# A change to a kernel

A Trainium2 kernel in Tile. Each change is traced through the code before it is run; then its result is given, and at the end why.

## The inputs

From the reference program:

~~~python
D_MODEL = 2048
BATCH = 1
SEQ = 512
DEPTH = 1
N_META = 16
CHUNK = 128
PAD = CHUNK - N_META
A_HEADS = 8
A_DK = 64
A_DV = 2 * A_DK
Q_W = A_HEADS * 2 * A_DK
V_W = A_HEADS * A_DV
D_SSM = D_MODEL
S_HEADDIM = 64
S_HEADS = D_SSM // S_HEADDIM
S_GROUPS = 4
S_HPG = S_HEADS // S_GROUPS
S_STATE = 128
S_CONV = 4
CONV_DIM = D_SSM + 2 * S_GROUPS * S_STATE
SPLIT_SIZES = [Q_W, Q_W, V_W, V_W, D_SSM, CONV_DIM, S_HEADS, D_MODEL, D_MODEL]
P_IN = sum(SPLIT_SIZES)
SPLIT_IDX = [int(v) for v in np.cumsum(SPLIT_SIZES)[:-1]]
EPS = 1e-6
NEG = -1e30
kernel_name = 'hybrid_diffattn_ssd_gated_merge'
_first_inputs = setup_inputs
_narrow_inputs = setup_inputs
~~~

The reference program's inputs, by name, type and shape:

~~~text
x: float32 [1, 512, 2048]
meta: float32 [16, 2048]
norm_g: float32 [1, 2048]
w_in: float32 [1, 2048, 13344]
conv_w: float32 [1, 4, 3072]
conv_b: float32 [1, 3072]
dt_bias: float32 [1, 32]
a_log: float32 [1, 32]
d_skip: float32 [1, 32]
ssm_norm_g: float32 [1, 2048]
lam_q1: float32 [1, 64]
lam_k1: float32 [1, 64]
lam_q2: float32 [1, 64]
lam_k2: float32 [1, 64]
subln_g: float32 [1, 128]
w_br_attn: float32 [1, 1024, 2048]
w_br_ssm: float32 [1, 2048, 2048]
w_out: float32 [1, 2048, 2048]
final_g: float32 [2048]
~~~

## The kernel

This version passes the check below. Parts that the changes do not touch are left out, as marked.

~~~python
from contextlib import ExitStack
import numpy as np
import concourse.bass as bass
import concourse.tile as tile
from concourse import mybir
from concourse._compat import with_exitstack
from concourse.masks import make_identity
F32 = mybir.dt.float32
F32R = mybir.dt.float32r
AF = mybir.ActivationFunctionType
ALU = mybir.AluOpType
PSUM = bass.MemoryType.PSUM
DRAM = bass.MemoryType.DRAM
P = 128
D = 2048
S = 512
M = 16
L = S + M
HL = L // 2
KT = D // P
NT = S // P
OUT = (KT, P, S)
EPS = 1e-6
NH = 8
NG = 4
# ... lines 26 to 32 stand in the diff
ORDER_FIRST = ("P1", "P2")
ORDER_REST = ("P6", "P7", "P4", "P3", "P5")
ORDER_LAST = ("P1", "P2", "P6", "P7", "P4", "P3", "P5")
K_IN = (list(range(8)), list(range(8, 16)))
K_ATT = ([0, 2, 4, 6], [1, 3, 5, 7])
K_OUT = (list(range(0, KT, 2)), list(range(1, KT, 2)))
K_SSM = ([4 * g + j for g in range(NG) for j in range(2)], [4 * g + 2 + j for g in range(NG) for j in range(2)])
def plan():
    def gate(name, i):
        return (name, i, "S", "in", [({"ma": C_MA, "ms": C_MS, "z": C_Z}[name] + 256 * i, 256)])
# ... lines 43 to 45 left out
    for h in range(NH):
        jobs.append(("kv", h, "S", "in", [(C_K + P * h, P), (C_V + P * h, P)]))
        jobs.append(("qg", h, "S", "in", [(C_Q + P * h, P), (C_G + P * h, P)]))
    jobs += [gate("ma", i) for i in range(2, MA_FIRST)]
    for g in range(NG):
        jobs.append(("bc", g, "S", "in", [(C_B + P * g, P), (C_C + P * g, P)]))
    for j in range(8):
        jobs.append(("xs", j, "S", "in", [(C_X + 256 * j, 256)]))
# ... lines 54 to 60 stand in the diff
    for i in range(8):
        jobs.append(("ys", i, "S", "ssm", [(256 * i, 256)]))
    for i in range(8):
        jobs.append(("out", i, "F" if i == 0 else "S", "out", [(256 * i, 256)]))
    return jobs
def halves(mat):
    return {"in": K_IN, "att": K_ATT, "ssm": K_SSM, "out": K_OUT}[mat]
def pack_weights(mats):
    out = []
    for _, _, form, mat, cols in plan():
# ... lines 71 to 73 left out
        if form in "SA":
# ... lines 75 to 79 left out
            out.append(w.reshape(P, -1, 1024).transpose(1, 0, 2))
# ... lines 81 to 100 left out
def block_kernel(ctx, tc, t_in, out):
    nc = tc.nc
    act, dve, pool, pe, sp = (nc.scalar, nc.vector, nc.gpsimd, InOrder(tc, nc.tensor), nc.sync)
    wd = t_in["w_all"]
    jobs = plan()
    const = ctx.enter_context(tc.tile_pool(name="const", bufs=1))
    wp = ctx.enter_context(tc.tile_pool(name="wp", bufs=1))
    xb = ctx.enter_context(tc.tile_pool(name="xb", bufs=1))
    dram = ctx.enter_context(tc.tile_pool(name="dram", bufs=1, space=DRAM))
    pss = ctx.enter_context(tc.tile_pool(name="pss", bufs=1, space=PSUM))
    def side_ps():
        return pss.tile([P, 512], F32, tag="s", bufs=4, name="s_ps")
    def dense_ps():
        return psd.tile([P, 512], F32, tag="d", bufs=ps_bufs, name="d_ps")
    d_ths = dram.tile([KT, P, S], F32, name="d_ths")
# ... lines 116 to 119 left out
    d_acs = dram.tile([32, S], F32, name="d_acs")
    d_dt = dram.tile([32, L], F32, name="d_dt")
# ... lines 122 to 125 left out
    for _, _, form, mat, _ in jobs:
# ... lines 127 to 142 left out
    def split(src, n=512):
        h = wp.tile([P, 512], F32R, tag="wh", bufs=5, name="wh")
        l = wp.tile([P, 512], F32R, tag="wl", bufs=5, name="wl")
        act.activation(h[:, :n], src, AF.Copy)
        dve.tensor_tensor(l[:, :n], src, h[:, :n].bitcast(F32), ALU.subtract)
        return h, l
    def padd(dst, a, b):
        pool.tensor_tensor(dst, a, b, ALU.add)
    def psub(dst, a, b):
        pool.tensor_tensor(dst, a, b, ALU.subtract)
    def vsub(dst, a, b):
        dve.tensor_tensor(dst, a, b, ALU.subtract)
    def vadd(dst, a, b):
        dve.tensor_tensor(dst, a, b, ALU.add)
    def pmul(dst, a, b):
        pool.tensor_tensor(dst, a, b, ALU.mult)
    tasks, active = [], []
    pace = {"space": 3, "since": 1 << 30, "max": 3, "steps": 1}
    def run_side():
        pace["since"] += 1
        if tasks and len(active) < pace["max"] and pace["since"] >= pace["space"]:
            active.append(tasks.pop(0))
            pace["since"] = 0
        for g in list(active):
            if next(g, 0) is not None:
                active.remove(g)
    def drain():
# ... lines 170 to 175 stand in the diff
        mat = jobs[ji][3]
# ... lines 177 to 182 stand in the diff
        def ahead(b, u):
            return wt[tiles_of[first][("A11", "A12").index(b)]][:, u * 512:(u + 1) * 512]
        def sums(p, u):
            us = slice(u * 512, (u + 1) * 512)
            pump()
            if p == "P6":
                if u == 0:
                    parity[0] ^= 1
                    for i in range(2):
                        st[("S1", "S2")[i]] = wp.tile([P, 1024], F32, tag=("S", "So")[i ^ parity[0]], bufs=1, name="S")
# ... lines 193 to 198 left out
        def prep(p, u, block=block):
# ... lines 200 to 203 left out
            if u == nu - 1:
                release(({"P1": 1, "P2": 1} if block == ahead else {"P7": 2, "P4": 1, "P3": 1}).get(p, 0))
# ... lines 206 to 223 left out
                act.activation(ctile("c1"), a, AF.Copy)
# ... lines 225 to 246 left out
        def mm(p, u, h, l):
            if u == 0:
                st["ps"] = dense_ps()
            ps = st["ps"]
            xh, xl = xv[TOK[p]]
            for k in range(4):
                kk = 4 * u + k
                ks = slice(k * P, (k + 1) * P)
                for i, (a, x) in enumerate(((h, xh), (h, xl), (l, xh))):
                    pe.matmul(ps[:, :width], lhsT=a[:, ks], rhs=x[:, kk, lo:lo + width],
                              start=(kk == 0 and i == 0), stop=(kk == kp - 1 and i == 2))
            if u == nu - 1:
                later(lambda: post(p, ps))
        def unit(p, u, part):
            src = ahead if part is ORDER_FIRST else block
            return (lambda: sums(p, u)), (lambda: prep(p, u, src)), (lambda hl: mm(p, u, *hl))
        for part in (order,) if first is None else (ORDER_FIRST, ORDER_REST):
            for p in part:
                for u in range(nu):
                    yield unit(p, u, part)
    def plain(ji, evac, lo=0, width=256, banks=None):
# ... lines 268 to 280 stand in the diff
        def mm(c, u, h, l):
            first, last = c == 0 and u == 0, c == nc_ - 1 and u == 1
            if first:
                st["b"] = banks() if banks else [dense_ps() for _ in range(4)]
            for f in range(2):
# ... lines 286 to 292 stand in the diff
                            pe.matmul(b[:, :width], lhsT=a[:, cs], rhs=x[:, ki, lo:lo + width],
                                      start=(first and k == 0 and i == 0), stop=(last and k == 1 and i == 2))
                    if last:
                        evac(f, n, b[:, :width])
        for c in range(nc_):
            for u in range(2):
                yield None, (lambda c=c, u=u: prep(c, u)), (lambda hl, c=c, u=u: mm(c, u, *hl))
    SUMS, LOOK = 2, 3
    summed, waiting, posts = [], [], []
    def later(fn, units=1):
        if units == 0:
            fn()
        else:
            posts.append([units, fn])
    def run_posts():
        due, rest = [], []
        for e in posts:
            e[0] -= 1
            (rest if e[0] >= 0 else due).append(e)
        posts[:] = rest
        for _, fn in due:
            fn()
    def run_unit():
        hl, mm, beside, after = waiting.pop(0)
# ... lines 317 to 323 left out
    def prepare():
        prep, *rest = summed.pop(0)
        waiting.append((prep(), *rest))
        if len(waiting) > LOOK:
            run_unit()
    def dense(units, beside=True, after=None, before=None):
        units = list(units)
        for i, (sums, prep, mm) in enumerate(units):
            if len(summed) >= SUMS:
                prepare()
            if before and i in before:
                before[i]()
            if sums:
                sums()
            summed.append((prep, mm, beside, after if i == len(units) - 1 else None))
    def flush_units():
        while summed:
            prepare()
        while waiting:
            run_unit()
    def flush():
        flush_units()
        while posts:
            run_posts()
    job_at = {(j[0], j[1]): ji for ji, j in enumerate(jobs)}
    def cload(name, shape, pl=None):
        t = (pl or const).tile(shape, F32, name=f"c_{name}")
        sp.dma_start(t, t_in[name])
        return t
    def xslot(pl, tag, shape):
        n = shape[0] * shape[1]
        t = pl.tile([P, 8 * (256 if pl is yp else HL)], F32R, tag=tag, bufs={"x": 8, "y": 6}[tag], name=tag)
        return t[:, :n].rearrange("p (k n) -> p k n", k=shape[0])
# ... lines 357 to 362 left out
    yp = None
# ... lines 364 to 374 left out
        xv[v] = tuple(xslot(xb, "x", (8, HL)) for _ in range(2))
    xv["B12"] = tuple(xslot(xt, "y", (8, HL)) for _ in range(2))
    mw = wp.tile([P, 1024], F32, tag="S", bufs=1, name="S")
# ... lines 378 to 380 left out
    HK = (slice(0, 4), slice(4, 8))
# ... lines 382 to 396 left out
    quad_load("B12")
    pump(4)
    quad_load("B22")
    lv = st0.tile([P, 4, 64], F32, name="lv")
    sp.dma_start(lv, t_in["lam"])
    gat = cload("subln_g", [P, 1])
    ident = const.tile([P, P], F32, name="ident")
    make_identity(nc, ident)
    ones = const.tile([P, 1], F32, name="ones")
    pool.memset(ones, 1.0)
    mhalf = const.tile([P, 8], F32, name="mhalf")
    pool.memset(mhalf, -0.5)
    r5 = const.tile([P, NT + 1], F32, name="r5")
    ss = const.tile([P, NT + 1, 2], F32, name="ss")
    s5 = const.tile([P, NT + 1], F32, name="s5")
    nlam = const.tile([P, 1], F32, name="nlam")
    ls = const.tile([P, 2], F32, name="ls")
    dve.memset(ss, 0.0)
    MC = 2
# ... lines 416 to 422 stand in the diff
                squares(mw[at], at, MC, i)
            dve.tensor_copy(ss[:M, MC, 1:2], ss[32:32 + M, MC, 1:2])
# ... lines 425 to 431 stand in the diff
        ps = side_ps()
        for j in range(2):
            c = 2 * n + j + n
            pe.matmul(ps[:, j * P:(j + 1) * P], lhsT=r5[:, c:c + 1].to_broadcast([P, P]), rhs=ident,
                      start=True, stop=True)
        act.activation(rb[:, n, 8:], ps[:, :2 * P], AF.Copy)
        if n == 0:
            ps = side_ps()
            pe.matmul(ps[:, :M], lhsT=r5[:M, MC:MC + 1].to_broadcast([M, P]), rhs=ident[:M, :M],
                      start=True, stop=True)
            act.activation(rb[:, :, :8], ps[:, :M].rearrange("p (n t) -> p n t", n=2), AF.Copy)
    def raw(v, ks):
        g0, n = 8 * (int(v[1]) - 1), int(v[2]) - 1
        for k in range(ks.start, ks.stop):
            q = quad[v][:, k]
            dve.scalar_tensor_tensor(q, q, gn[:, g0 + k:g0 + k + 1], rb[:, n], ALU.mult, ALU.mult)
        xsplit(xv[v], quad[v][:, ks], ks)
    def x_t(v, d, p, m):
        for ks in HK:
            vsub(d[:, ks], p[:, ks], m[:, ks])
            xsplit(xv[v], d[:, ks], ks)
    def late(v, d, p, m):
        xv[v] = tuple(xslot(*((xb, "x") if v == "T1" else (xt, "y")), (8, HL)) for _ in range(2))
# ... lines 455 to 464 left out
    def gate_job(name, idx, spill, order=ORDER):
        th = {}
        def dst(f, n):
            if f not in th:
                th[f] = gq.tile([P, S], F32, tag="gth", bufs=2, name="gth")
            return th[f][:, 256 * n:256 * (n + 1)]
        def fin(f, n, d):
            def squash():
                act.activation(d, d, AF.Tanh, scale=0.5)
                act.activation(d, d, AF.Copy, scale=0.5, bias=0.5)
                if n == 1:
                    sp.dma_start(spill[2 * idx + f], th[f])
            later(squash, 1)
        return strassen(job_at[name, idx], 256, 8, dst, fin, order=order)
# ... lines 479 to 501 left out
    def dt_mm(w):
        for n in range(2):
            ps = side_ps()
            for k in range(KT):
                x = quad[(("B11", "B12") if k < 8 else ("B21", "B22"))[n]]
                j = k % 4
                pe.matmul(ps[32 * j:32 * j + 32, :HL], lhsT=w[:, 32 * k:32 * k + 32], rhs=x[:, k % 8],
                          start=k < 4, stop=k >= KT - 4)
            act.activation(dtc[:, HL * n:HL * (n + 1)], ps[:, :HL], AF.Copy)
        release()
        def summed():
            for n in range(2):
                ns = slice(HL * n, HL * (n + 1))
                ps = side_ps()
                pe.matmul(ps[:32, :HL], lhsT=sel, rhs=dtc[:, ns], start=True, stop=True)
                act.activation(dtc[:32, ns], ps[:32, :HL], AF.Copy)
                sp.dma_start(d_dt[:, 8 * n:8 * n + 8], dtc[:32, HL * n:HL * n + 8])
                sp.dma_start(d_dt[:, M + 256 * n:M + 256 * (n + 1)], dtc[:32, HL * n + 8:HL * (n + 1)])
        later(summed, 2)
    def kv_job(hd, tiles, first=None):
# ... lines 522 to 524 left out
    def dt_tile():
        pump()
        return wt[tiles_of[job_at["dt", 0]][0]]
    kv0 = {}
    kv0_units = list(kv_job(0, kv0, job_at["kva", 0]))
# ... lines 530 to 542 stand in the diff
    stx.close()
    atx = ExitStack()
    ab = atx.enter_context(tc.tile_pool(name="att", bufs=2))
    tb = ab.tile([P, 912], F32, tag="tb", bufs=1, name="tb")
    def qg_job(hd, qT, sg):
        def dst(f, n):
            return (sg if f else qT)[:, 256 * n:256 * (n + 1)]
        def fin(f, n, d):
            if f == 1:
                th = ab.tile([P, 256], F32, tag="gt", bufs=2, name="gt")
                act.activation(th, d, AF.Tanh, scale=0.5)
                later(lambda: dve.scalar_tensor_tensor(d, th, 1.0, d, ALU.add, ALU.mult))
        return strassen(job_at["qg", hd], 256, 8, dst, fin)
    def qk_parts(hd, qT, kT, qs, ks, kl):
        lo_, hi_ = slice(0, 64), slice(64, 128)
        scale = -0.125 * 2.0 ** (hd + 1)
        act.activation(ks[lo_, 0], kT[lo_], AF.Copy)
        act.activation(ks[hi_, 1], kT[hi_], AF.Copy)
        act.activation(qs[lo_, 0], qT[lo_], AF.Copy, scale=scale)
        act.activation(qs[hi_, 1], qT[hi_], AF.Copy, scale=scale)
        yield
        dve.tensor_tensor(kl[lo_], kT[lo_], ks[lo_, 0].bitcast(F32), ALU.subtract)
# ... lines 565 to 571 left out
    def attn_rows(hd, i, qs, ks, kl, vt, hs):
# ... lines 573 to 582 left out
        def scores(*maps):
            rows = slice(i * P, (i + 1) * P)
# ... lines 585 to 602 left out
        if n == n0:
            scores(0, 1)
            yield
            biased(0)
        else:
            scores(0)
            yield
            biased(0)
            scores(1)
            yield
# ... lines 613 to 616 left out
        yield
        for m in range(2):
            act.activation(pr[m][:, :n], pr[m][:, :n], AF.Exp, scale=-slope, bias=mn[:, m:m + 1],
                           accum_out=sm[:, m, i:i + 1])
        yield
        cc = ab.tile([P, 1], F32, tag="cc", bufs=2, name="cc")
        dve.reciprocal(cc, sm[:, 1, i:i + 1])
        dve.scalar_tensor_tensor(cc, cc, nlam, sm[:, 0, i:i + 1], ALU.mult, ALU.mult)
# ... lines 625 to 630 stand in the diff
        for j in range(i + 1):
            pe.transpose(ps[:, j * P:(j + 1) * P], a[:, j * P:(j + 1) * P], ident)
        pa = ps[:M, 3 * P:] if i < 3 else side_ps()[:M, :P]
        pe.transpose(pa, a[:, (i + 1) * P:n], ident)
        yield
        act.activation(at[:, :i + 1, :], ps[:, :(i + 1) * P], AF.Copy)
        dve.tensor_copy(ax, pa)
        yield
        for j in range(i + 1):
            pe.matmul(o_ps[:, i, :], lhsT=at[:, j, :], rhs=vt[:, j, :], start=(j == 0), stop=False)
        pe.matmul(o_ps[:, i, :], lhsT=ax, rhs=vt[:M, i + 1, :], start=False, stop=True)
        yield
    def attn_out(hd, sg, hs):
        for _ in range(4):
            yield
        sm, o_ps = hs["sm"], hs["o"]
        ssq = ab.tile([P, NT], F32, tag="ssq", bufs=2, name="ssq")
        r0 = ab.tile([P, NT], F32, tag="r0", bufs=2, name="r0")
        og = ab.tile([P, NT, P], F32, tag="at", bufs=1, name="og")
        for i in range(NT):
            act.activation(og[:, i, :], o_ps[:, i, :], AF.Square, accum_out=ssq[:, i:i + 1])
        dve.reciprocal(r0, sm[:, 0, :])
        yield
        dve.tensor_tensor(ssq, ssq, r0, ALU.mult)
        dve.tensor_tensor(ssq, ssq, r0, ALU.mult)
# ... lines 656 to 663 stand in the diff
            pe.transpose(ps[:, i * P:(i + 1) * P], og[:, i, :], ident)
        yield
        dve.scalar_tensor_tensor(sg, ps, gat, sg, ALU.mult, ALU.mult)
        sp.dma_start(d_oa[hd % 2, :, :, hd // 2].rearrange("t p n -> p t n"), sg.rearrange("p (t n) -> p t n", t=2))
        yield
    def v_tokens(vT, vt):
        ps = side_ps()
        for j in range(4):
            pe.transpose(ps[:, j * P:(j + 1) * P], vT[:, j * P:(j + 1) * P], ident)
        px = side_ps()
        pe.transpose(px[:M, :P], vT[:, 4 * P:], ident)
        yield
        act.activation(vt[:, 0:4, :], ps, AF.Copy)
        act.activation(vt[:M, 4, :], px[:M, :P], AF.Copy)
        yield
    SC = 2
    def head_tasks(hd, qT, kT, vT, vt, sg):
        hs = {}
        qs = ab.tile([P, 2, S], F32R, tag="qs", bufs=1, name="qs")
        ks = ab.tile([P, 2, L], F32R, tag="ks", bufs=1, name="ks")
        kl = ab.tile([P, L], F32R, tag="kl", bufs=1, name="kl")
        tasks.append(v_tokens(vT, vt))
        tasks.append(qk_parts(hd, qT, kT, qs, ks, kl))
        for i in range(NT):
            tasks.append(attn_rows(hd, i, qs, ks, kl, vt, hs))
        tasks.append(attn_out(hd, sg, hs))
    for hd in range(NH):
        qT = ab.tile([P, S], F32, tag="qT", bufs=1, name="qT")
        kT = ab.tile([P, L], F32, tag="kT", bufs=1, name="kT")
        vT = ab.tile([P, L], F32, tag="vT", bufs=1, name="vT")
        vt = ab.tile([P, 5, P], F32, tag="vt", bufs=1, name="vt")
        sg = (ab.tile([P, S], F32, tag="sg", bufs=1, name="sg") if hd % 2 else
              gq.tile([P, S], F32, tag="gth", bufs=2, name="sg"))
        if hd == 0:
            kv0.update(kT=kT, vT=vT)
            dense(kv0_units[8:])
            pool.iota(tb, pattern=[[-1, 912]], base=400, channel_multiplier=1,
                      allow_small_or_imprecise_dtypes=True)
            pool.affine_select(out=tb, in_=tb, compare_op=ALU.is_ge, fill=FAR, base=400,
                               pattern=[[-1, 912]], channel_multiplier=1)
        else:
            dense(kv_job(hd, dict(kT=kT, vT=vT)))
        dense(qg_job(hd, qT, sg), after=lambda a=(hd, qT, kT, vT, vt, sg): head_tasks(*a))
    for i in range(2, MA_FIRST):
        dense(gate_job("ma", i, d_tha))
# ... lines 709 to 714 stand in the diff
        dve.tensor_scalar(cw, cw, 0.5, None, ALU.mult)
        dve.tensor_scalar(cb, cb, 0.5, None, ALU.mult)
        def conv(raw, ft):
            v = sb.tile([P, L], F32, tag="cv", bufs=3, name="cv")
            th = sb.tile([P, L], F32, tag="cth", bufs=2, name="cth")
            def taps():
                for j in (2, 1, 0):
                    dve.scalar_tensor_tensor(v, raw[:, j:j + L], cw[:, ft, j:j + 1], v, ALU.mult, ALU.add)
            def gated():
                dve.scalar_tensor_tensor(v, th, 1.0, v, ALU.add, ALU.mult)
                sp.dma_start(d_x[ft], v)
            act.activation(v, raw[:, 3:3 + L], AF.Identity, scale=cw[:, ft, 3:4], bias=cb[:, ft:ft + 1])
# ... lines 727 to 729 left out
        def conv_job(ji, fts):
            raws = {}
            def dst(f, n):
                if f not in raws:
                    raws[f] = sb.tile([P, L + 3], F32, tag="raw", bufs=4, name="raw")
                    pool.memset(raws[f][:, 0:3], 0.0)
                return natural(raws[f][:, 3:], n)
            def fin(f, n, d):
# ... lines 738 to 809 stand in the diff
            if f not in sz:
                sz[f] = gq.tile([P, S], F32, tag="gth", bufs=2, name="gth")
            return sz[f][:, 256 * n:256 * (n + 1)]
        def fin(f, n, d):
            def squash():
                t = sb.tile([P, 256], F32, tag="zt", bufs=1, name="zt")
                act.activation(t, d, AF.Tanh, scale=0.5)
                later(lambda: gated(t))
            def gated(t):
                dve.scalar_tensor_tensor(d, t, 1.0, d, ALU.add, ALU.mult)
                if n == 1:
                    sp.dma_start(d_sz[2 * idx + f], sz[f])
            later(squash, 2 if (f, n) == (0, 1) else 0)
        return strassen(job_at["z", idx], 256, 8, dst, fin)
    def ssd_group(g):
        hs = slice(g * HPG, (g + 1) * HPG)
        fs_ = slice(4 * g, 4 * g + 4)
        def bc(ap2):
            return ap2.unsqueeze(2).to_broadcast([ap2.shape[0], HPG, 64])
        def v3(ap2):
            return ap2.rearrange("p (h d) -> p h d", h=HPG)
        def load(c):
# ... lines 832 to 839 left out
            if c > 0:
                r["mm"] = sb.tile([P, HPG, P], F32, tag="mm", bufs=2, name="mm")
# ... lines 842 to 848 left out
        def chunk(c):
# ... lines 850 to 853 left out
            xT, bT, cT = now["x"][:, :, :n], now["bc"][:, 0, :n], now["bc"][:, 1, :n]
# ... lines 855 to 863 left out
            if c > 0:
                pe.matmul(pb[:, P:2 * P], lhsT=bT, rhs=cT, start=True, stop=True)
                mm = now["mm"]
# ... lines 867 to 897 left out
            if c < NT:
                st_ps = side_ps()
                pe.matmul(st_ps, lhsT=btok[:n], rhs=xdd[:n], start=True, stop=True)
                s_new = sb.tile([P, 512], F32, tag="state", bufs=2, name="state")
                cur["s"] = s_new
                if c > 0:
                    pmul(v3(s_new), v3(s_prev), bc(dec[:, c, hs]))
            yield
            if c > 0:
                y = sb.tile([P, 512], F32, tag="y", bufs=1, name="y")
# ... lines 908 to 910 left out
            elif c < NT:
                dve.tensor_tensor(s_new, st_ps, s_new, ALU.add)
            yield
            if c == 0:
                return
            dg = side_ps()
            for h in range(HPG):
                pe.matmul(dg[64 * (h % 2):64 * (h % 2) + 64, (h // 2) * P:(h // 2 + 1) * P],
                          lhsT=xdt[:, h * 64:(h + 1) * 64], rhs=mm[:, h, :], start=True, stop=True)
            yield
            dve.tensor_tensor(y, dg, y, ALU.add)
            padd(y, y, xT.rearrange("p f t -> p (f t)"))
# ... lines 923 to 932 stand in the diff
            yield
# ... lines 934 to 939 stand in the diff
            yield
            for f in range(4):
                dve.scalar_tensor_tensor(gz[:, f], gz[:, f], gss[:, 4 * g + f:4 * g + f + 1], pr[:, :P],
                                         ALU.mult, ALU.mult)
            to = ((c - 1) % 2) * P
            for kh in range(2):
                sp.dma_start(d_yg[kh, (c - 1) // 2][:, 2 * g:2 * g + 2, to:to + P], gz[:, 2 * kh:2 * kh + 2])
            yield
        for c in range(NT + 1):
            tasks.append(chunk(c))
    oq = {}
    def att_quarter(v):
        s_ = xslot(xb, "x", (8, 256))
        xatt[v] = (s_[:, 0:4], s_[:, 4:8])
        for o in (slice(0, 2), slice(2, 4)):
            xsplit(xatt[v], oq[v][:, o], o)
    xatt = {}
# ... lines 957 to 959 left out
    for name, i in rest[:-1]:
        if name == "z":
            dense(z_job(i), after=(lambda g=i // 2: ssd_group(g)) if i % 2 else None)
        else:
            dense(gate_job(name, i, d_tha if name == "ma" else d_ths))
    drain()
    sctx.close()
    yst = actx.enter_context(tc.tile_pool(name="yst", bufs=1))
    for v, (kh, t) in (("B11", (0, 0)), ("B12", (0, 1)), ("B21", (1, 0)), ("B22", (1, 1))):
# ... lines 969 to 978 stand in the diff
    yp = ctx.enter_context(tc.tile_pool(name="yp", bufs=1))
    gp = ctx.enter_context(tc.tile_pool(name="gp", bufs=2))
    def mtile(name):
        return yp.tile([P, 8, 256], F32, tag="m", bufs=4, name=name)
    def ya_job(idx):
        t = {}
        def evac(f, n, b):
            if n == 0:
                t[f] = gp.tile([P, S], F32, tag=("cth", "cv")[idx % 2], bufs=2, name="cth")
                sp.dma_start(t[f], d_tha[2 * idx + f])
            d = t[f][:, 256 * n:256 * (n + 1)]
            dve.tensor_tensor(d, b, d, ALU.mult)
            if n == 1:
                sp.dma_start(d_t1[2 * idx + f], t[f])
        return plain(job_at["ya", idx], evac)
    def ys_job(idx, mq):
        t = {}
        def dst(f, n):
            if f not in t:
                t[f] = (gp.tile([P, S], F32, tag="cth", bufs=2, name="cth"),
                        gp.tile([P, S], F32, tag="cv", bufs=2, name="cv"))
                sp.dma_start(t[f][0], d_ths[2 * idx + f])
                sp.dma_start(t[f][1], d_t1[2 * idx + f])
            return mq[f, n][:, idx]
        def fin(f, n, d):
            ns = slice(256 * n, 256 * (n + 1))
            pmul(d, d, t[f][0][:, ns])
            vadd(d, d, t[f][1][:, ns])
        return strassen(job_at["ys", idx], 256, 0, dst, fin)
    xy = {v: tuple(xslot(yp, "y", (8, 256)) for _ in range(2)) for v in ("B11", "T1", "T2")}
    def ssm_operands():
        parts = [slice(0, 4), slice(4, 8)]
        qs = []
        for kh, t in ((0, 0), (0, 1), (1, 1), (1, 0)):
            qs.append(mtile("yq"))
            for o in parts:
                sp.dma_start(qs[-1][:, o], d_yg[kh, t][:, o])
                yield
        y11, y12, y22, y21 = qs
        for v, d, (p, m) in (("B11", y11, (None, None)), ("T1", y11, (y12, y11)), ("T2", y11, (y22, y11)),
                             ("T3", y12, (y22, y12)), ("T4", y11, (y21, y11))):
            if v not in xy:
                xy[v] = tuple(xslot(xb, "x", (8, 256)) for _ in range(2))
            for o in parts:
                if p is not None:
                    vsub(d[:, o], p[:, o], m[:, o])
                xsplit(xy[v], d[:, o], o)
# ... lines 1026 to 1042 stand in the diff
    def out_operand(v, *parts):
        if v not in xo:
            xo[v] = tuple(xslot(yp, "y", (8, 256)) if v in ("B11", "B12", "T3", "T4") else xslot(xb, "x", (8, 256))
                          for _ in range(2))
        d, p, m = {"B11": (m11, None, None), "B12": (m12, None, None), "B21": (m21, None, None),
                   "B22": (m22, None, None), "T1": (m11, m12, m11), "T2": (m11, m22, m11),
                   "T3": (m12, m22, m12), "T4": (m11, m21, m11)}[v]
        for o in parts:
            if p is not None:
                vsub(d[:, o], p[:, o], m[:, o])
# ... lines 1053 to 1069 stand in the diff
    pool.memset(sqa, 0.0)
    res = []
    def out_job(idx):
        xr = []
        for f in range(2):
            xr.append(gp.tile([P, 2, 256], F32, tag="cth", bufs=2, name="xr"))
            h, k = divmod(2 * idx + f, 8)
            for n in range(2):
                sp.dma_start(xr[f][:, n], t_in["xT"][{0: n, 1: 3 - n}[h], :, k, 8:])
        def dst(f, n):
            if len(res) <= idx // 2:
                res.append(yp.tile([P, 4, S], F32, tag="m", bufs=4, name="res"))
            return res[-1][:, 2 * (idx % 2) + f, 256 * n:256 * (n + 1)]
        add = vadd if idx == 7 else padd
        def finish(f, n, d, at=1):
            ft = 2 * idx + f
            sq = sqs[:, (f + n) % 2]
            def summed():
                add(sqa[:, n], sqa[:, n], sq)
                act.activation(d, d, AF.Copy, scale=fg[:, ft:ft + 1])
                if idx == 7 and f == 0:
                    final(n)
            later(lambda: act.activation(sq, d, AF.Square), at if idx < 7 else 0)
            later(summed, at + 1 if idx < 7 else 0)
        def residual(f, n, d):
            add(d, d, xr[f][:, n])
        def fin(f, n, d):
            if idx < 7 or n == 0:
                residual(f, n, d)
            later(lambda: finish(f, n, d), 0 if idx == 7 else 1)
        def evac(f, n, b):
            d = dst(f, n)
            vadd(d, b, xr[f][:, n])
            finish(f, n, d, 1 + 2 * f)
        if idx == 0:
            return plain(job_at["out", idx], evac)
        return strassen(job_at["out", idx], 256, 0, dst, fin, residual if idx == 7 else None)
    def final(n):
        fr = gp.tile([P, 2], F32, tag="fr", bufs=2, name="fr")
        rf = (gp if n == 0 else wp).tile([P, HL], F32, tag=("rf", "c1")[n], bufs=1, name="rf")[:, :256]
        ps = side_ps()
        for j in range(2):
            pe.matmul(ps[:, j:j + 1], lhsT=sqa[:, n, j * P:(j + 1) * P], rhs=ones, start=True, stop=True)
        dve.tensor_scalar(fr, ps[:, 0:2], 1.0 / D, EPS, ALU.mult, ALU.add)
        pool.tensor_tensor(fr, fr, mhalf[:, 0:2], ALU.pow)
        pb = side_ps()
        for j in range(2):
            pe.matmul(pb[:, j * P:(j + 1) * P], lhsT=fr[:, j:j + 1].to_broadcast([P, P]), rhs=ident,
                      start=True, stop=True)
        act.activation(rf, pb[:, :256], AF.Copy)
        def scale(q, a, b, eng):
            r = res[q][:, a:b, 256 * n:256 * (n + 1)]
            eng.tensor_tensor(r, r, rf.unsqueeze(1).to_broadcast([P, b - a, 256]), ALU.mult)
            sp.dma_start(out[4 * q + a:4 * q + b, :, 256 * n:256 * (n + 1)].rearrange("f p t -> p f t"), r)
        parts = [(0, 0, 2, pool), (1, 0, 4, dve), (0, 2, 4, pool), (2, 0, 4, dve), (3, 0, 4, dve)]
        if n == 0:
            scaled.append(lambda p=parts[3:]: [scale(*x) for x in p])
            parts = parts[:3]
        else:
            scaled[0]()
# ... lines 1130 to 1140 stand in the diff
    w_in = a["w_in"][0]
    x = a["x"][0]
    hT = [np.concatenate([a["meta"][8 * n:8 * n + 8], x[256 * n:256 * n + 256]], axis=0).T.reshape(KT, P, HL)
          for n in range(2)]
    xT = np.stack([hT[n][k:k + 8].transpose(1, 0, 2) for k, n in ((0, 0), (0, 1), (8, 1), (8, 0))])
    o = {
        "w_all": pack_weights({"in": w_in, "dt": w_in[:, C_DT:C_DT + 32], "att": a["w_br_attn"][0], "ssm": a["w_br_ssm"][0], "out": a["w_out"][0]}),
        "xT": xT,
        "x": x,
        "meta": a["meta"],
        "norm_g": a["norm_g"][0].reshape(KT, P).T,
        "conv_w": a["conv_w"][0].reshape(4, 24, P).transpose(2, 1, 0),
        "conv_b": a["conv_b"][0].reshape(24, P).T,
        "dt_bias": np.broadcast_to(a["dt_bias"][0], (P, 32)),
        "a_log": np.broadcast_to(a["a_log"][0], (P, 32)),
        "d_skip": np.repeat(a["d_skip"][0], 64).reshape(KT, P).T,
        "ssm_g": a["ssm_norm_g"][0].reshape(KT, P).T,
        "subln_g": a["subln_g"][0].reshape(P, 1),
        "lam": np.broadcast_to(np.stack([a["lam_q1"][0], a["lam_k1"][0], a["lam_q2"][0], a["lam_k2"][0]]), (P, 4, 64)),
        "final_g": a["final_g"].reshape(KT, P).T,
    }
    return {k: np.ascontiguousarray(v) for k, v in o.items()}
def kernel(**inputs):
# ... lines 1164 to 1166 left out
    arrays, t_in = {}, {}
    for name, a in _laid_out(inputs).items():
        arrays[f"in_{name}"] = a
        t_in[name] = nc.dram_tensor(f"in_{name}", a.shape, mybir.dt.from_np(a.dtype), kind="ExternalInput").ap()
# ... lines 1171 to 1175 left out
~~~

## The check

Each version is built for the chip and then run in the instruction-level simulator with its race detector on. The run must end, and the outputs must be finite and agree with the reference within bounds. A version can fail by a data race, a semaphore race, a deadlock, NaN or inf, wrong values, a read of memory that it has not written, or a refusal by the build. The simulator fills memory that was never written with NaN and refuses most reads of bytes that still belong to an earlier tile. Tile gives a tile its slot at its first write; tiles of one tag take their slots in the order in which the code first writes them, while other ready work may be reordered; a deadlock over slots is found when the kernel is built.

## Change 1, to the kernel above

~~~diff
--- before.py
+++ after.py
@@ -26,7 +26,7 @@
 HPG = 8
 LAM_INIT = 0.2
 FAR = 1e33
-MA_FIRST = 4
+MA_FIRST = 5
 C_Q, C_K, C_V, C_G, C_Z, C_X = 0, 1024, 2048, 3072, 4096, 6144
 C_B, C_C, C_DT, C_MA, C_MS = 8192, 8704, 9216, 9248, 11296
 ORDER = ("P1", "P6", "P7", "P4", "P2", "P3", "P5")
@@ -54,7 +54,7 @@
     rest = [("ma", i) for i in range(MA_FIRST, 8)] + [("ms", i) for i in range(8)]
     for g in range(NG):
         jobs += [gate("z", 2 * g), gate("z", 2 * g + 1)]
-        for _ in range((2, 2, 2, 6)[g]):
+        for _ in range((1, 2, 2, 6)[g]):
             jobs.append(gate(*rest.pop(0)))
     for i in range(8):
         jobs.append(("ya", i, "F", "att", [(256 * i, 256)]))
@@ -170,6 +170,7 @@
         while tasks or active:
             run_side()
     xv = {}
+    tok = {"xv": xv}
     TOK = {"P1": "B11", "P5": "T1", "P6": "T2", "P7": "T3", "P4": "T4", "P2": "B21", "P3": "B22"}
     parity = [0]
     def strassen(ji, width, lo, dst, fin, end=None, first=None, order=ORDER):
@@ -177,6 +178,7 @@
         kp = 4 if mat == "att" else 8
         nu = kp // 4
         st = {}
+        xv = tok["xv"]
         def block(b, u):
             at = {"A11": 0, "A21": 1, "A22": 2, "A12": 3}[b] * nu + u
             return wt[tiles_of[ji][at // 2]][:, (at % 2) * 512:(at % 2 + 1) * 512]
@@ -268,13 +270,14 @@
         mat = jobs[ji][3]
         nc_ = len(tiles_of[ji])
         st = {}
+        xv = tok["xv"]
         def prep(c, u):
             pump()
             r = split(wt[tiles_of[ji][c]][:, u * 512:(u + 1) * 512])
             if u == 1:
                 release(1)
             return r
-        def tok(kk):
+        def rows(kk):
             if mat in ("att", "out"):
                 return ("B11", "B12") if kk % 2 == 0 else ("B21", "B22"), kk // 2
             return ("B11", "B12") if kk < 8 else ("B21", "B22"), kk % 8
@@ -286,7 +289,7 @@
                 for n in range(2):
                     b = st["b"][2 * f + n]
                     for k in range(2):
-                        q, ki = tok(4 * c + 2 * u + k)
+                        q, ki = rows(4 * c + 2 * u + k)
                         xh, xl = xv[q[n]]
                         cs = slice(k * 2 * P + f * P, k * 2 * P + (f + 1) * P)
                         for i, (a, x) in enumerate(((h, xh), (h, xl), (l, xh))):
@@ -416,7 +419,6 @@
     def squares(x, at, col, i):
         act.activation(x, x, AF.Square, accum_out=ss[at, col, i:i + 1])
     def token_scale(n):
-        c0, c1 = ((0, 3), (3, 5))[n]
         if n == 0:
             for i in range(2):
                 at = slice(32 * i, 32 * i + M)
@@ -425,7 +427,8 @@
         for t in (2 * n, 2 * n + 1):
             for i in range(2):
                 squares(xw[t][:, 1024 * i:1024 * (i + 1)], slice(0, P), t + n, i)
-        cs = slice(c0, c1)
+    def token_spread(n):
+        cs = slice(*((0, 3), (3, 5))[n])
         dve.tensor_tensor(s5[:, cs], ss[:, cs, 0], ss[:, cs, 1], ALU.add)
         dve.tensor_scalar(s5[:, cs], s5[:, cs], 1.0 / D, EPS, ALU.mult, ALU.add)
         pool.tensor_tensor(r5[:, cs], s5[:, cs], mhalf[:, cs], ALU.pow)
@@ -530,13 +533,15 @@
     ma0, ma1 = plain_gate(0), plain_gate(1)
     def begin():
         token_scale(0)
+        token_spread(0)
         raw("B11", HK[0])
     def second():
-        token_scale(1)
+        token_spread(1)
         raw("B12", HK[0])
     dense(kv0_units[:4] + ma0[:5] + [(None, dt_tile, dt_mm)] + ma0[5:] + ma1 + kv0_units[4:8], before={
         0: begin, 1: lambda: raw("B11", HK[1]), 2: lambda: raw("B21", HK[0]), 3: lambda: raw("B21", HK[1]),
-        5: second, 7: lambda: raw("B12", HK[1]), 9: lambda: raw("B22", HK[0]), 11: lambda: raw("B22", HK[1]),
+        5: lambda: token_scale(1), 8: second, 10: lambda: raw("B12", HK[1]), 11: lambda: raw("B22", HK[0]),
+        13: lambda: raw("B22", HK[1]),
         15: lambda: late("T1", q11, q12, q11), 17: lambda: late("T2", q11, q22, q11),
         20: lam, 22: lambda: late("T3", q12, q22, q12)})
     late("T4", q11, q21, q11)
@@ -625,6 +630,9 @@
         a = pr[0]
         dve.scalar_tensor_tensor(a[:, :n], pr[1][:, :n], cc, a[:, :n], ALU.mult, ALU.add)
         yield
+        if i == 0:
+            yield
+            yield
         at = ab.tile([P, 4, P], F32, tag="at", bufs=1, name="at")
         ax = ab.tile([M, P], F32, tag="ax", bufs=1, name="ax")
         ps = side_ps()
@@ -656,8 +664,10 @@
         dve.tensor_scalar(ssq, ssq, 1.0 / P, EPS, ALU.mult, ALU.add)
         pool.tensor_tensor(ssq, ssq, mhalf[:, :NT], ALU.pow)
         yield
+        yield
         dve.tensor_tensor(r0, r0, ssq, ALU.mult)
         dve.tensor_tensor(og, o_ps, r0.unsqueeze(2).to_broadcast([P, NT, P]), ALU.mult)
+        yield
         yield
         ps = side_ps()
         for i in range(NT):
@@ -709,6 +719,82 @@
     flush()
     drain()
     atx.close()
+    sctx = ExitStack()
+    ssc = sctx.enter_context(tc.tile_pool(name="ssc", bufs=1))
+    tri = ssc.tile([P, P], F32, name="tri")
+    pool.memset(tri, 1.0)
+    pool.affine_select(out=tri, in_=tri, compare_op=ALU.is_ge, fill=0.0, base=0,
+                       pattern=[[1, P]], channel_multiplier=-1)
+    gss = cload("ssm_g", [P, KT], ssc)
+    dve.tensor_scalar(gss, gss, 0.5, None, ALU.mult)
+    dtb = cload("dt_bias", [P, 32], ssc)
+    al = cload("a_log", [P, 32], ssc)
+    dsk = cload("d_skip", [P, KT], ssc)
+    dtk = ssc.tile([P, 5, 32], F32, name="dtk")
+    acs = ssc.tile([P, 5, 32], F32, name="acs")
+    eac = ssc.tile([P, 5, 32], F32, name="eac")
+    dec = ssc.tile([P, 5, 32], F32, name="dec")
+    dds = ssc.tile([P, 5, 32], F32, name="dds")
+    def decays(sb):
+        dtx = sb.tile([32, L], F32, tag="dtx", bufs=1, name="dtx")
+        sp.dma_start(dtx, d_dt)
+        x5, e5, s5_, q5 = eac, dec, dds, acs
+        dve.memset(x5, 0.0)
+        yield
+        ps = side_ps()
+        pe.transpose(ps[:M, 0:32], dtx[:, :M], ident[:32, :32])
+        for c in range(NT):
+            pe.transpose(ps[:, 32 * (c + 1):32 * (c + 2)], dtx[:, M + c * P:M + (c + 1) * P], ident[:32, :32])
+        yield
+        dve.tensor_tensor(x5[:M, 0, :], ps[:M, 0:32], dtb[:M], ALU.add)
+        dve.tensor_tensor(x5[:, 1:, :], ps[:, 32:160].rearrange("p (c h) -> p c h", c=NT),
+                          dtb.unsqueeze(1).to_broadcast([P, NT, 32]), ALU.add)
+        yield
+        act.activation(e5, x5, AF.Abs)
+        act.activation(e5, e5, AF.Exp, scale=-1.0)
+        yield
+        yield
+        dve.tensor_scalar(s5_, e5, 2.0, None, ALU.add)
+        dve.reciprocal(s5_, s5_)
+        dve.tensor_tensor(s5_, s5_, e5, ALU.mult)
+        dve.tensor_tensor(e5, s5_, s5_, ALU.mult)
+        dve.tensor_scalar(q5, e5, 1.0 / 17.0, None, ALU.mult)
+        for n in (15, 13, 11, 9, 7, 5, 3):
+            if n in (15, 9):
+                yield
+            dve.scalar_tensor_tensor(q5, q5, 1.0 / n, e5, ALU.add, ALU.mult)
+        yield
+        dve.scalar_tensor_tensor(q5, q5, 1.0, s5_, ALU.add, ALU.mult)
+        dve.tensor_scalar(dtk, x5, 0.0, None, ALU.max)
+        dve.scalar_tensor_tensor(dtk, q5, 2.0, dtk, ALU.mult, ALU.add)
+        dve.tensor_copy(x5[:, 0, :], dtk[:, 0, :])
+        dve.memset(dtk[:, 0, :], 0.0)
+        dve.tensor_copy(dtk[:M, 0, :], x5[:M, 0, :])
+        act.activation(al, al, AF.Exp)
+        da = e5
+        dve.scalar_tensor_tensor(da, dtk, -1.0, al.unsqueeze(1).to_broadcast([P, 5, 32]), ALU.mult, ALU.mult)
+        yield
+        yield
+        yield
+        ps = side_ps()
+        pe.matmul(ps[:, :160], lhsT=tri, rhs=da, start=True, stop=True)
+        pe.matmul(ps[:, 160:320], lhsT=ones.to_broadcast([P, P]), rhs=da, start=True, stop=True)
+        yield
+        dve.tensor_copy(acs, ps[:, :160])
+        dve.tensor_tensor(dds, ps[:, 160:320], acs, ALU.subtract)
+        act.activation(dec, ps[:, 160:320], AF.Exp)
+        yield
+        act.activation(dds, dds, AF.Exp)
+        dve.tensor_tensor(dds, dds, dtk, ALU.mult)
+        yield
+        ps = side_ps()
+        for c in range(NT):
+            pe.transpose(ps[:32, c * P:(c + 1) * P], acs[:, c + 1, :], ident)
+        yield
+        acT = sb.tile([32, S], F32, tag="dtx", bufs=1, name="acT")
+        act.activation(acT, ps[:32, :], AF.Copy)
+        sp.dma_start(d_acs, acT)
+        yield
     with tc.tile_pool(name="conv", bufs=2) as sb:
         cw = cload("conv_w", [P, 24, 4], sb)
         cb = cload("conv_b", [P, 24], sb)
@@ -738,72 +824,14 @@
                 if n == 1:
                     later(lambda: conv(raws[f], fts[f]), f)
             return strassen(ji, HL, 0, dst, fin)
+        tasks.append(decays(sb))
         for g in range(NG):
             dense(conv_job(job_at["bc", g], [16 + g, 20 + g]))
         for j in range(8):
             dense(conv_job(job_at["xs", j], [2 * j, 2 * j + 1]))
         flush()
-    sctx = ExitStack()
-    ssc = sctx.enter_context(tc.tile_pool(name="ssc", bufs=1))
+        drain()
     sb = sctx.enter_context(tc.tile_pool(name="ssd", bufs=2))
-    tri = ssc.tile([P, P], F32, name="tri")
-    pool.memset(tri, 1.0)
-    pool.affine_select(out=tri, in_=tri, compare_op=ALU.is_ge, fill=0.0, base=0,
-                       pattern=[[1, P]], channel_multiplier=-1)
-    gss = cload("ssm_g", [P, KT], ssc)
-    dve.tensor_scalar(gss, gss, 0.5, None, ALU.mult)
-    dtb = cload("dt_bias", [P, 32], ssc)
-    al = cload("a_log", [P, 32], ssc)
-    dsk = cload("d_skip", [P, KT], ssc)
-    dtx = sb.tile([P, 8 * P], F32, tag="mm", bufs=2, name="mm")[:32, :L]
-    sp.dma_start(dtx, d_dt)
-    dtk = ssc.tile([P, 5, 32], F32, name="dtk")
-    acs = ssc.tile([P, 5, 32], F32, name="acs")
-    eac = ssc.tile([P, 5, 32], F32, name="eac")
-    dec = ssc.tile([P, 5, 32], F32, name="dec")
-    dds = ssc.tile([P, 5, 32], F32, name="dds")
-    x5, e5, s5_, q5 = eac, dec, dds, acs
-    dve.memset(x5, 0.0)
-    ps = side_ps()
-    pe.transpose(ps[:M, 0:32], dtx[:, :M], ident[:32, :32])
-    for c in range(NT):
-        pe.transpose(ps[:, 32 * (c + 1):32 * (c + 2)], dtx[:, M + c * P:M + (c + 1) * P], ident[:32, :32])
-    dve.tensor_tensor(x5[:M, 0, :], ps[:M, 0:32], dtb[:M], ALU.add)
-    dve.tensor_tensor(x5[:, 1:, :], ps[:, 32:160].rearrange("p (c h) -> p c h", c=NT),
-                      dtb.unsqueeze(1).to_broadcast([P, NT, 32]), ALU.add)
-    act.activation(e5, x5, AF.Abs)
-    act.activation(e5, e5, AF.Exp, scale=-1.0)
-    dve.tensor_scalar(s5_, e5, 2.0, None, ALU.add)
-    dve.reciprocal(s5_, s5_)
-    dve.tensor_tensor(s5_, s5_, e5, ALU.mult)
-    dve.tensor_tensor(e5, s5_, s5_, ALU.mult)
-    dve.tensor_scalar(q5, e5, 1.0 / 17.0, None, ALU.mult)
-    for n in (15, 13, 11, 9, 7, 5, 3):
-        dve.scalar_tensor_tensor(q5, q5, 1.0 / n, e5, ALU.add, ALU.mult)
-    dve.scalar_tensor_tensor(q5, q5, 1.0, s5_, ALU.add, ALU.mult)
-    dve.tensor_scalar(dtk, x5, 0.0, None, ALU.max)
-    dve.scalar_tensor_tensor(dtk, q5, 2.0, dtk, ALU.mult, ALU.add)
-    dve.tensor_copy(x5[:, 0, :], dtk[:, 0, :])
-    dve.memset(dtk[:, 0, :], 0.0)
-    dve.tensor_copy(dtk[:M, 0, :], x5[:M, 0, :])
-    act.activation(al, al, AF.Exp)
-    da = e5
-    dve.scalar_tensor_tensor(da, dtk, -1.0, al.unsqueeze(1).to_broadcast([P, 5, 32]), ALU.mult, ALU.mult)
-    ps = side_ps()
-    pe.matmul(ps[:, :160], lhsT=tri, rhs=da, start=True, stop=True)
-    pe.matmul(ps[:, 160:320], lhsT=ones.to_broadcast([P, P]), rhs=da, start=True, stop=True)
-    dve.tensor_copy(acs, ps[:, :160])
-    dve.tensor_tensor(dds, ps[:, 160:320], acs, ALU.subtract)
-    act.activation(dec, ps[:, 160:320], AF.Exp)
-    act.activation(eac, acs, AF.Exp)
-    act.activation(dds, dds, AF.Exp)
-    dve.tensor_tensor(dds, dds, dtk, ALU.mult)
-    ps = side_ps()
-    for c in range(NT):
-        pe.transpose(ps[:32, c * P:(c + 1) * P], acs[:, c + 1, :], ident)
-    acT = sb.tile([P, 8 * P], F32, tag="mm", bufs=2, name="mm")[:32, :S]
-    act.activation(acT, ps[:32, :], AF.Copy)
-    sp.dma_start(d_acs, acT)
     def z_job(idx):
         th, sz = {}, {}
         def dst(f, n):
@@ -923,10 +951,13 @@
             pmul(gz, y.rearrange("p (f t) -> p f t", f=4), gz)
             yield
             yield
+            yield
             act.activation(y, gz.rearrange("p f t -> p (f t)"), AF.Square)
             yield
             padd(y[:, :256], y[:, :256], y[:, 256:])
             padd(y[:, :P], y[:, :P], y[:, P:256])
+            yield
+            yield
             yield
             pq = pso.tile([P, P], F32, tag="o", bufs=1, name="n_ps")
             pe.matmul(pq[:, 0:1], lhsT=y[:, :P], rhs=ones, start=True, stop=True)
@@ -934,6 +965,7 @@
             sq = sb.tile([P, 1], F32, tag="sq", bufs=2, name="sq")
             dve.tensor_scalar(sq, pq[:, 0:1], 0.25 / 512.0, EPS, ALU.mult, ALU.add)
             pool.tensor_tensor(sq, sq, mhalf[:, 0:1], ALU.pow)
+            yield
             yield
             pr = pso.tile([P, P], F32, tag="o", bufs=1, name="n_ps")
             pe.matmul(pr[:, :P], lhsT=sq.to_broadcast([P, P]), rhs=ident, start=True, stop=True)
@@ -969,10 +1001,10 @@
         oq[v] = yst.tile([P, 4, 256], F32, name=f"oq{v}")
         sp.dma_start(oq[v], d_oa[kh, t])
     name, i = rest[-1]
-    dense(gate_job(name, i, d_ths, ORDER_LAST), before={8 + j: (lambda v=v: att_quarter(v))
+    dense(gate_job(name, i, d_ths, ORDER_LAST), before={6 + j: (lambda v=v: att_quarter(v))
                                             for j, v in enumerate(("B11", "B12", "B21", "B22"))})
     flush()
-    xv.update(xatt)
+    tok["xv"] = xatt
     actx.close()
     ps_bufs = 4
     psd = ctx.enter_context(tc.tile_pool(name="psd2", bufs=1, space=PSUM))
@@ -1026,17 +1058,16 @@
                 yield
         yq.update(B21=y21, B22=y22)
     def ssm_late(v, o):
-        if v not in xv or xv[v] is not xy.get(v):
-            xv[v] = xy[v] = tuple(xslot(xb, "x", (8, 256)) for _ in range(2))
+        if v not in xy:
+            xy[v] = tuple(xslot(xb, "x", (8, 256)) for _ in range(2))
         xsplit(xy[v], yq[v][:, o], o)
     yq = {}
     prep_ys = ssm_operands()
     tasks.append(prep_ys)
     for i in range(8):
         dense(ya_job(i))
-    flush()
     drain()
-    xv.update(xy)
+    tok["xv"] = xy
     mq = {fn: mtile(f"mq{fn[0]}{fn[1]}") for fn in ((1, 1), (1, 0), (0, 0), (0, 1))}
     m11, m12, m21, m22 = mq[0, 0], mq[0, 1], mq[1, 0], mq[1, 1]
     xo = {}
@@ -1053,17 +1084,16 @@
             xsplit(xo[v], d[:, o], o)
     QV = ("B11", "B12", "B21", "B22")
     early = {7 + 2 * j: (lambda v=v: out_operand(v, slice(0, 3), slice(3, 6))) for j, v in enumerate(QV)}
-    soon = {1 + 2 * j + k: (lambda v=v, k=k: ssm_late(v, slice(4 * k, 4 * k + 4)))
+    soon = {5 + 2 * j + k: (lambda v=v, k=k: ssm_late(v, slice(4 * k, 4 * k + 4)))
             for j, v in enumerate(("B21", "B22")) for k in range(2)}
     for i in range(8):
         dense(ys_job(i, mq), before=soon if i == 0 else early if i == 7 else None)
-    flush()
-    for v in QV:
-        out_operand(v, slice(6, 8))
-    xv.update(xo)
+    tok["xv"] = xo
     def late_operand(v):
         out_operand(v, slice(0, 4), slice(4, 8))
-        xv[v] = xo[v]
+    def last_parts():
+        for v in QV:
+            out_operand(v, slice(6, 8))
     fg = cload("final_g", [P, KT], gp)
     sqa = gp.tile([P, 2, 256], F32, tag="cv", bufs=2, name="sqa")
     sqs = gp.tile([P, 2, 256], F32, tag="cv", bufs=2, name="sqs")
@@ -1130,11 +1160,10 @@
         for x in parts:
             scale(*x)
     scaled = []
-    early = {0: {0: "T1", 2: "T2", 4: "T3"}, 1: {1: "T4"}}
+    late_at = {2: last_parts}
+    late_at.update({k: (lambda v=v: late_operand(v)) for k, v in ((3, "T1"), (4, "T2"), (6, "T3"), (8, "T4"))})
     for i in range(8):
-        dense(out_job(i), before={k: (lambda v=v: late_operand(v)) for k, v in early.get(i, {}).items()})
-        if i == 0:
-            flush_units()
+        dense(out_job(i), before=late_at if i == 1 else None)
     flush()
 def _laid_out(inp):
     a = {k: np.asarray(v) for k, v in inp.items()}
~~~

### Trace

1. The diff in order.
   - `MA_FIRST` 4 to 5, and the plan's `(2,2,2,6)` to `(1,2,2,6)`: weight job order.
   - `tok = {"xv": xv}`, read in `strassen` and `plain`; inner `tok` renamed `rows`.
   - `token_scale` split, `token_spread` added; `before` indices moved (`ss`, `s5`, `r5`, `rb`).
   - Extra yields in `attn_rows`, `attn_out` and `chunk` (tags `at`, `y`, `o`).
   - The decay block becomes the task `decays(sb)` beside the conv jobs, with `ssc` opened earlier and tag `dtx`; the `eac` Exp is gone.
   - `att_quarter` at 6+j instead of 8+j; flushes removed around ya/ys/out; `ssm_late` at 5..8; `last_parts` and `late_operand` moved into out job 1 (tags `x`, `y`, `m`, `cth`, `cv`).

2. Plan. `rest` holds 3 + 8 = 11 gates, and 1+2+2+6 = 11. `range(2, MA_FIRST)` appears both in the plan and in the kernel. The kernel's own `rest` is built in lines left out.

3. Names. Both functions are generators, so `xv = tok["xv"]` binds when `dense` calls `list(units)`. `kv0_units` binds the base dict early, and `raw` and `late` fill that same dict. ya units still queued after `tok["xv"] = xy` keep `xatt`. The inner function and its one caller are renamed to `rows`.

4. Pipeline lag. At index i, `prepare()` precedes `before[i]`. With SUMS=2 and LOOK=3, index 6 starts with summed {4,5} and waiting {1,2,3}; `prepare` runs unit 1. Units i-4..i-1 stay pending, so unit j issues at j+5.

5. First job. ma0[0] is unit 4 and issues at 9; `raw("B12", HK[0])` is at 8. Unit 6 needs k 4,5, issues at 11, and HK[1] is at 10. Unit 8 needs B22 k 0,1 at 13, written at 11. `dt_mm` is unit 9, issues at 14, and B22 HK[1] is at 13. `late("T1")` overwrites q11 at 15, after that issue. `token_spread(1)` reads columns 3,4, which `token_scale(1)` filled at 5. For n=0 the slice 0..3 covers MC=2. Everything precedes its reader.

6. Attention yields. Could row 1's `at` be first written before row 0's last read? Row 1 starts at least three steps later. Row 0's two extra yields reduce the gap, but `at` is written one step after the transposes and read one step later. A gap of 1 puts row 1's first write at t+2, in the same step as row 0's matmuls but traced after them, since row 0 comes first in `active`. Some row lines are left out. Each `o_ps` group is complete inside one segment, so a start flag breaks no open sum. The Trainium skill's PSUM page says `first_mm` clears bits, not data.

7. `decays`. `dtx` is loaded from `d_dt`, which `dt_mm` wrote long before. `acT` shares tag `dtx` with bufs=1, but `dtx`'s last read is the first transposes, already traced. `da` lives in `dec`; both matmuls read it before `dec` is rewritten, and Tile orders that. `drain()` runs inside the conv `with`, so no task outlives `sb`. Pools nest: ssc, conv closed, ssd. The addition to conv is about 4.4 KiB of ssc plus 2112 bytes, after the larger attention pool has closed. PE transposes write F32 to PSUM, and dve and act evacuate it.

8. Is anything lost? The old block had `act.activation(eac, acs, AF.Exp)`; the new one does not, so `eac` keeps dt plus bias (its chunk 0 column overwritten). Does `chunk` read `eac`? The printed lines read only `dec`. `y` is feature-major: `dg` lands at `64*(h%2)` partitions with tokens on the free axis, so a token-partition factor such as `eac` would not fit there directly, while `d_acs` serves a broadcast. Lines 855-910 are partly left out, so this stays a residual doubt, not a finding.

9. Chunk yields. `y` has bufs=1. Relative to its first write the norm matmul moves from step 6 to 9. Can chunks 2 and 3, if they are only three steps apart, fill the side ring before chunk 1's `pq`? In that case, if the cross-term PSUM comes from `side_ps`, that holds two tiles for chunk 2 and two for chunk 3 at step 7: four, equal to bufs=4. `max` 3 admits no fourth chunk, and `pq` uses `pso`, so PE reaches it. For tag `o`, `pr(1)` at 12 precedes `pq(2)`, and its reader is dve, which needs no later PE work.

10. `att_quarter`. ORDER_LAST runs B11 in units 0,1 and B21 in units 2,3. At 6, unit 1 has issued; at 8, unit 3 has. The quarters at 6,7 take B11's two slots and those at 8,9 B21's. T3 and T4 of `xy` then fill the remaining four.

11. ys job 0. B21 needs xatt slots at 5 and B22 at 7. The last ya unit issues at index 4. P2 is unit 8, issued at 13, and its operand is written at 5,6; P3's at 7,8 for index 15.

12. Out job 0 has 8 units, and unit j reads ki=j. Unit 6 issues at overall index 11, job 1's index 3; `last_parts` is at job 1's index 2. ys unit 13 issues at index 4 and its post follows about a unit later, so columns 6 and 7 are final by 10. T1 overwrites m11 at 3, after `last_parts`. T2, T3 and T4 at 4, 6, 8 serve units issued at 7, 9, 11. `xo` T4 needs `xo` B12's slots, last read at job 1's index 4.

13. Slots in this phase. `res[0]` (tag `m`) is first written by the evacuation at job 1's index 4, while m12 and m22 are read until T3 at 6. Is there a cycle? The `vsub` and split for T3 need no later PE result, and the scheduler may place ready dve work ahead of the stalled write. PE waits for banks, then resumes. `xr` (tag `cth`) is now requested before ys 7's final fins. A cycle would require ys 7's f=0 tile to be first written after `xr`. P1, P6 and P7 post by about index 11 of that job, and U2 must be kept until P5, most plausibly through `dst(0,1)`; the post body is left out. `sqa` waits likewise for fins that need nothing from it.

14. Weighing. No printed line gives a certain fault. The riskiest new access is `res[0]`'s write against the live `mq` tiles, closed by T3's independence from PE. The possible use of `eac` and the hidden `dst` order remain, the former giving wrong values, the latter a deadlock. The forecast is a pass.

Verdict before the run: it passes the check (chance of passing: 77 in 100).

### Result

The version deadlocked.

~~~text
DeadlockException: Deadlock detected!
Tile cth_20819 (needed by I-20821, InstDMACopy from kernel.py::1032) is waiting for a slot of tag 'cth' (without tag= or offset=, a tile's tag is its name) of pool 'gp' (bufs=2); all of that tag's slots are held by xr_20778, xr_20781.
Tile w_21215 (needed by I-21216, InstDMACopy from kernel.py::137) is waiting for a slot of tag 'w' (without tag= or offset=, a tile's tag is its name) of pool 'wp' (bufs=5); all of that tag's slots are held by w_20844, w_20883, w_20947, w_21015, w_21213.
Tile wh_21161 (needed by I-21163, InstActivation from kernel.py::146) is waiting for a slot of tag 'wh' (without tag= or offset=, a tile's tag is its name) of pool 'wp' (bufs=5); all of that tag's slots are held by wh_20983, wh_21011, wh_21041, wh_21081, wh_21119.
Tile y_21254 (needed by I-21257, InstActivation from kernel.py::362) is waiting for a slot of tag 'y' (without tag= or offset=, a tile's tag is its name) of pool 'yp' (bufs=6); all of that tag's slots are held by y_20635, y_20636, y_20678, y_20679, y_21201, y_21202.
If the tiles on a line above must be live at the same time, raise bufs= for their tag or give some of them another tag.
  line 1201, in kernel: with tile.TileContext(nc, schedule_with_timeline_sim=True) as tc:
~~~

## Trying a fix

Step 13 named this condition but dismissed it. `cth_20819`, loaded at line 1032 in `ys_job`'s `dst`, waits behind `xr_20778` and `xr_20781`. `out_job(0)` runs its `xr` loads at the call, while ys 7's units 9 to 13 are pending; the removed `flush()` before that loop had traced them first. Ys 7's second tile, likely `f == 0`, then follows both `xr` tiles in two slots. They are freed only by `evac`, behind ys 7's matmuls on PE, whose banks need the stalled result. The `w`, `wh` and `y` lines follow from that stall. The repair tried here is to trace job 0's `xr` after ys 7's last `cth` and before job 1's `xr`. Restoring the flush would undo the overlap; deferring the load keeps it. Later calls meet only `xr` tiles already written.

~~~diff
--- before.py
+++ after.py
@@ -1100,6 +1100,5 @@
     pool.memset(sqa, 0.0)
     res = []
-    def out_job(idx):
-        xr = []
+    def load_residual(idx, xr):
         for f in range(2):
             xr.append(gp.tile([P, 2, 256], F32, tag="cth", bufs=2, name="xr"))
@@ -1107,4 +1106,5 @@
             for n in range(2):
                 sp.dma_start(xr[f][:, n], t_in["xT"][{0: n, 1: 3 - n}[h], :, k, 8:])
+    def out_job(idx, xr):
         def dst(f, n):
             if len(res) <= idx // 2:
@@ -1164,5 +1164,8 @@
     late_at.update({k: (lambda v=v: late_operand(v)) for k, v in ((3, "T1"), (4, "T2"), (6, "T3"), (8, "T4"))})
     for i in range(8):
-        dense(out_job(i), before=late_at if i == 1 else None)
+        xr = []
+        if i > 0:
+            load_residual(i, xr)
+        dense(out_job(i, xr), before={0: {7: lambda xr=xr: load_residual(0, xr)}, 1: late_at}.get(i))
     flush()
 def _laid_out(inp):
~~~

Ys 7's unit 13 issues at out job 0's index 4, and its post should follow about a unit later, so index 7 lies behind every `cth` write of ys 7 and ahead of `evac` at job 1's index 4. No space is added. `sqa` still takes a `cv` slot early, but the first ys 7 tile frees the other. The main risk is `res[0]` waiting on T3, or a wrong value that the deadlock hid. Chance of passing: 80 in 100.

The patched version passed the check.

The run confirms that tracing job 0's `xr` loads at index 7 lets the build finish; the patched version was not run on a chip. The patch cures the fault for the check and keeps the overlap, but gives up the earlier load. "whose banks need the stalled result" is false: `dst` returns a slice of `mq` for the sums, and only `pmul` needs `cth`. `f == 0` and the post's timing rest on left-out lines. `sqa` is still written early, under `cv`.

## Why change 1 failed

The rule, from the statement of the check, is that tiles of one tag are first written in code order. Before the change, the flush after the ys jobs put every request of ys job 7 in front of `out_job(0)`, a plain function whose loads are traced when it is called.

The link that closes the cycle is data, not a PSUM bank. Both `xr` tiles live until `evac` of out job 0 runs `vadd(d, b, xr[f][:, n])`. That sum `b` includes column 7 of the `mq` operands, split by `last_parts`. Column 7 must first pass through ys job 7's `pmul(d, d, t[f][0][:, ns])`, which for one f needs the waiting tile. The cycle is therefore `cth`, fin, `last_parts`, out matmuls, `evac`, `xr`, `cth`. Tracing the loads after ys job 7's last request of the tag breaks it, since that request then waits for nothing of out job 0.

On a chip. The build stops while the instructions are being ordered, so no program exists and nothing reaches a chip.

The trace in hindsight. Step 13 reached the place and closed it wrongly: "A cycle would require ys 7's f=0 tile to be first written after `xr`." A tile of either f suffices, because `dst` creates one per f under `if f not in t`. Nor was the lifetime of `xr` followed to `evac`.

The trace's own count showed the exposure. Unit j issues at index j+5 and the ys job has 14 units, so at the call of `out_job(0)` the last issued unit is 8. Unit 9, the second of P2, and the units of P3 and P5 had not issued, so those products had not posted. "U2 must be kept until P5, most plausibly through `dst(0,1)`" was a guess at the left-out post body, and the verdict leaned on it.

"`sqa` waits likewise for fins that need nothing from it" looked at earlier tiles, not at later ys requests queued behind `sqa`. The patched version leaves that order and passes, so it closes no cycle here. Step 12's "columns 6 and 7 are final by 10" took the ys 7 fins as able to run, which the missing slot prevents for the waiting f. Step 7's "about 4.4 KiB of ssc" is a miscount: the printed shapes of the moved tiles add up to 4096 bytes per partition. The fault does not turn on it.

To carry over. When a flush between two pipelined jobs is removed, list for every tag they share the tiles that the deferred posts of the old job still request, for each f, and compare them with tiles the new job's plain function writes at call time. If the new tiles leave no slot free for an old request and are released only by work that depends on that request, the tag's slots close a cycle.
